# A change to a kernel

A Trainium2 kernel in raw Bass for eight cores. Each change is traced through the code before it is run; then its result is given, and at the end why.

## The inputs

From the reference program:

~~~python
D_MODEL = 1024
BATCH = 16
SEQ = 256
DEPTH = 2
DEC_BATCH = 2
DEC_SEQ = 1024
PAST_LEN = 512
GRID_W = 64
N_MIXERS = 2
N_REC = (DEPTH + 1) // 2
N_ATT = DEPTH // 2
HEAD_DIM = 128
N_HEADS = D_MODEL // HEAD_DIM
N_KV_HEADS = 2
GROUP = N_HEADS // N_KV_HEADS
QKV_DIM = (N_HEADS + 2 * N_KV_HEADS) * HEAD_DIM
ROPE_THETA = 10000.0
Q_BLOCK = 128
D_RNN = D_MODEL
LRU_BLOCKS = 16
LRU_BLOCK_W = D_RNN // LRU_BLOCKS
CONV_W = 4
LRU_C = 8.0
D_FF = 2816
N_SUB = 3
EPS = 1e-6
F32 = jnp.float32
def setup_inputs(seed: int = 0) -> dict:
    key = jax.random.key(seed)
    ks = jax.random.split(key, 26)
    def nrm(k, shape, s):
        return jax.random.normal(k, shape, F32) * s
    u = jax.random.uniform(ks[15], (N_REC, 2, D_RNN), F32, minval=0.9, maxval=0.999)
    a0 = u ** (1.0 / LRU_C)
    lam = jnp.log(a0) - jnp.log1p(-a0)
    return {
        "x_prompt": nrm(ks[0], (BATCH, SEQ, D_MODEL), 1.0),
        "x_sample": nrm(ks[1], (DEC_BATCH, DEC_SEQ, D_MODEL), 1.0),
        "c": nrm(ks[2], (DEC_BATCH, D_MODEL), 1.0),
        "state_lru": nrm(ks[3], (DEC_BATCH, N_REC, 2, D_RNN), 0.5),
        "cache_k": nrm(ks[4], (DEC_BATCH, N_ATT, PAST_LEN, N_KV_HEADS, HEAD_DIM), 1.0),
        "cache_v": nrm(ks[5], (DEC_BATCH, N_ATT, PAST_LEN, N_KV_HEADS, HEAD_DIM), 1.0),
        "c_ctx": nrm(ks[6], (D_MODEL,), 1.0),
        "mod_w": nrm(ks[7], (DEPTH, D_MODEL, N_SUB * 3 * D_MODEL), 0.5 * D_MODEL ** -0.5),
        "mod_b": nrm(ks[8], (DEPTH, N_SUB * 3 * D_MODEL), 0.02),
        "norm_g": 1.0 + nrm(ks[9], (DEPTH, N_SUB, D_MODEL), 0.02),
        "ffn_w_gu": nrm(ks[10], (DEPTH, 2, D_MODEL, 2 * D_FF), D_MODEL ** -0.5),
        "ffn_w_down": nrm(ks[11], (DEPTH, 2, D_FF, D_MODEL), D_FF ** -0.5),
        "lru_w_in": nrm(ks[12], (N_REC, D_MODEL, 2 * D_RNN), D_MODEL ** -0.5),
        "lru_conv_w": nrm(ks[13], (N_REC, CONV_W, D_RNN), CONV_W ** -0.5),
        "lru_conv_b": nrm(ks[14], (N_REC, D_RNN), 0.01),
        "lru_gate_w": nrm(ks[16], (N_REC, 2, 2, LRU_BLOCKS, LRU_BLOCK_W, LRU_BLOCK_W), LRU_BLOCK_W ** -0.5),
        "lru_gate_b": nrm(ks[17], (N_REC, 2, 2, D_RNN), 0.01),
        "lru_lambda": lam,
        "lru_w_out": nrm(ks[18], (N_REC, D_RNN, D_MODEL), D_RNN ** -0.5),
        "att_w_qkv": nrm(ks[19], (N_ATT, D_MODEL, QKV_DIM), D_MODEL ** -0.5),
        "att_q_g": 1.0 + nrm(ks[20], (N_ATT, HEAD_DIM), 0.02),
        "att_k_g": 1.0 + nrm(ks[21], (N_ATT, HEAD_DIM), 0.02),
        "att_w_o": nrm(ks[22], (N_ATT, N_HEADS * HEAD_DIM, D_MODEL), (N_HEADS * HEAD_DIM) ** -0.5),
        "final_g": 1.0 + nrm(ks[23], (D_MODEL,), 0.02),
    }
~~~

## The kernel

This version passes the check below. Parts that the changes do not touch are left out, as marked.

~~~python
import contextlib
import numpy as np
import concourse.bass as bass
import concourse.mybir as mybir
from concourse.bass_utils import run_bass_kernel_spmd
F32 = mybir.dt.float32
BF16 = mybir.dt.bfloat16
ALU = mybir.AluOpType
AF = mybir.ActivationFunctionType
AX = mybir.AxisListType
D = 1024
DC = 8
T = 1024
TT = 2
H = 512
NSEG = 4
SEG = 256
DFF = 2816
FC = 22
HD = 128
# ... lines 21 to 25 left out
SCALE = float(HD) ** -0.5
NUNIT = 13
UNIT = FC * 128
TILE2K = 2048
EARLY = 5
NBANK = 8
N_FFN = [0, 2, 3, 5]
N_LRU, N_ATT, N_FIN = 1, 4, 6
# ... lines 34 to 38 left out
        self.skip = set()
        self.uses = [0] * n
        self.freed = [None] * n
        self.at = {}
    def take(self, key, freed=None, fixed=None, counts=True):
        if fixed is None:
            while self.next % self.n in self.skip:
                self.next += 1
            i = self.next % self.n
            self.next += 1
        else:
            i = fixed
        before = self.freed[i]
        self.at[key] = (i, self.uses[i])
        self.uses[i] += counts
        self.freed[i] = freed
        return i, self.uses[i], before
def build_program():
    nc = bass.Bass("TRN2", target_bir_lowering=False)
    PE, ACT, DVE, POOL, SP = nc.tensor, nc.scalar, nc.vector, nc.gpsimd, nc.sync
    def din(name, shape, dt=F32):
        return nc.dram_tensor(name, list(shape), dt, kind="ExternalInput").ap()
    def dout(name, shape, dt=F32):
        return nc.dram_tensor(name, list(shape), dt, kind="ExternalOutput").ap()
# ... lines 63 to 77 left out
    lru_w_in = din("lru_w_in", [DC, 128, 2048])
# ... lines 79 to 93 left out
    stack = contextlib.ExitStack()
    with stack:
        stack.enter_context(nc.allow_non_contiguous_dma(reason="small strided constant loads"))
        def sem(name):
            return stack.enter_context(nc.semaphore(name))
        def sems(name, n):
            return [sem(f"{name}{i}") for i in range(n)]
        def sb(name, shape, dt, on=None):
            return (on or stack).enter_context(nc.sbuf_tensor("s_" + name, shape, dt))
        full = sems("bank_full", NBANK)
# ... lines 104 to 106 left out
        gw_in = sem("gw_in")
# ... lines 108 to 115 left out
        lam_a = sem("lam_a")
        cond_silu = sem("cond_silu")
        squared = sems("squared", 7)
# ... lines 119 to 125 stand in the diff
        a_at = sem("a_at")
        asq_at = sem("asq_at")
        root_at = sem("root_at")
# ... lines 129 to 140 left out
        mod_at = sem("mod_at")
# ... lines 142 to 145 left out
        x_new = sems("x_new", 6)
        conv_at = sem("conv_at")
        lru_at = sem("lru_at")
# ... lines 149 to 160 left out
        ksq_at = sem("ksq_at")
        kssq_at = sem("kssq_at")
        fin_at = sem("fin_at")
# ... lines 164 to 172 stand in the diff
        stg = [sb(f"stg{i}", [128, 128], F32) for i in range(3)]
        cpack = sb("cpack", [128, 3 * 128], F32)
        ones_f = sb("ones_f", [128, 128], F32)
        ones_b = sb("ones_b", [128, 128], BF16)
        eps_sb = sb("eps_sb", [128, 1], F32)
        qh = sb("qh", [128, 1], F32)
        gw = sb("gw", [128, 4, DC, 128], BF16)
        lw = sb("lw", [128, 4, DC], F32)
        Lc = sb("Lc", [128, 2, DC], F32)
        hgb = sb("hgb", [128, 4, DC], F32)
# ... lines 183 to 185 left out
        modv = sb("modv", [128, 2, 72], F32)
        scs = sb("scs", [128, DC], BF16)
# ... lines 188 to 194 left out
        with contextlib.ExitStack() as es7:
            units += [sb(f"unit{NUNIT - 7}", [128, UNIT], BF16, es7)]
            with contextlib.ExitStack() as es6:
# ... lines 198 to 231 left out
                with contextlib.ExitStack() as es:
                    sb("pad_act0", [128, FC, H], BF16, es)
                    qT = sb("qT", [128, NH, T], BF16, es)
                    kT = sb("kT", [128, NKV, T], BF16, es)
                    qj = sb("qj", [128, HD], F32, es)
                    ssqk = sb("ssqk", [128, 16], F32, es)
# ... lines 238 to 253 stand in the diff
            qs = sb("qs", [128, NH, HD], F32, es)
            qr = [sb(f"qr{k}", [128, NH, HD], BF16, es) for k in range(2)]
# ... lines 256 to 262 stand in the diff
            [("modb0", mod_b[0].rearrange("(c f) -> c f", f=128), 72),
             ("cvec", cvec.rearrange("(c f) -> c f", f=128), 8),
             ("ng", norm_g.rearrange("l s (c f) -> (l s c) f", f=128), 48)],
# ... lines 266 to 284 left out
        modb_sb = [cview("modb0", 72), cview("modb1", 72)]
        ng_sb = cview("ng", 48).rearrange("p (l s c) -> p l s c", l=2, s=3)
        fg_sb = cview("fg", 8)
        h0_sb = cview("h0", 16).rearrange("p (r c) -> p r c", r=2)
# ... lines 289 to 298 left out
        def plan(key, last_use):
            i = min(range(NUNIT), key=lambda u: until[u])
            slot_before[key] = holder[i]
            until[i], holder[i] = last_use, key
            slot_total[i] += 16
            slot_want[key] = (i, slot_total[i])
            loads.append(key)
        def lend(first, key, last_use):
            for i in range(first, NUNIT):
                until[i], holder[i] = last_use, key
# ... lines 309 to 316 stand in the diff
            m0, n, _ = MOD_FFN[f]
            each = 2 if n > 11 else 1
            i = (k - 2 * EARLY - 1) // 3
            at = k > 2 * EARLY and (k - 2 * EARLY - 1) % 3 == 0 and i < 11
            return [m0 + each * i + e for e in range(each)] if at else []
        def mods_down(f, do):
            if f not in MOD_FFN:
                return []
            m0, n, n2 = MOD_FFN[f]
# ... lines 326 to 328 left out
        def plan_ffn(f, st):
            for j in range(EARLY):
                plan(("gu", f, j), (st, 0, last_step[j]))
            for j in range(EARLY, FC):
                plan(("gu", f, j), (st, 0, last_step[j]))
                for k in (last_step[j] - 1, last_step[j]):
                    for m in mods_after(f, k):
                        plan(("mod", m), (st, 0, k))
            for do in range(DC):
                plan(("dn", f, do), (st, 2, do))
                for m in mods_down(f, do):
# ... lines 340 to 352 stand in the diff
        plan_ffn(2, 3)
        lend(NUNIT - 7, "att tiles", (4, 8))
        for n_ in range(6):
            plan(("wq", n_), (4, 5 if n_ < 4 else 1))
# ... lines 357 to 363 stand in the diff
            i, want = slot_want[key]
            return units[i], slot_in[i], want
        def pe_mod(idx):
            slot, s_in, want = slot_view(("mod", idx))
            sv = slot[:, 0:TILE2K].rearrange("p (dc f) -> p dc f", dc=DC)
            b, n, freed = banks.take(("mod", idx), freed=(mod_at, idx + 1))
            if freed:
                PE.wait_ge(*freed)
            PE.wait_ge(s_in, want)
            if idx == 0:
                PE.wait_ge(cond_at, 1)
            for c2 in range(2):
                for dc in range(DC):
                    mm = PE.matmul(ps[b][:, c2:c2 + 1], sv[:, dc, c2 * 128:(c2 + 1) * 128], scs[:, dc:dc + 1],
# ... lines 378 to 383 stand in the diff
                _, _, freed = banks.take(("ss", s, tt), freed=(rstd_at[s], 2 * tt + 1), fixed=b, counts=False)
                if freed:
                    PE.wait_ge(*freed)
                if s == 0 and tt == 0:
                    PE.wait_ge(ones_at, 1)
            i = tt * DC + dc
            PE.wait_ge(squared[s], i + 1)
            PE.matmul(ps[b][:], ones_b[:], (sqx[dc - 4] if s == N_ATT + 1 and tt == 0 and dc >= 4 else sq[i % 4])[:],
                      start=(dc == 0),
                      stop=(dc == DC - 1)).then_inc(sq_summed[s], 1)
        def pe_ffn(f):
# ... lines 395 to 399 left out
            for k, (j, tt) in enumerate(steps):
                key = ("gu", f, j)
                slot, s_in, want = slot_view(key)
                sv = slot[:, 0:TILE2K].rearrange("p (dc g c) -> p dc g c", dc=DC, g=2)
                PE.wait_ge(s_in, want)
                for g in range(2):
# ... lines 406 to 411 left out
                    for dc in range(DC):
                        mm = PE.matmul(ps[b][:], sv[:, dc, g, :], hT[:, dc, half(tt)],
# ... lines 414 to 428 left out
            for tt in range(TT):
                for do in range(DC):
                    key = ("dn", f, do)
                    slot, s_in, want = slot_view(key)
                    sv = slot[:].rearrange("p (fc c) -> p fc c", fc=FC)
# ... lines 434 to 440 left out
                    for fc in range(FC):
                        if fc == FC - 1 and do == 0 and tt == 0:
                            PE.wait_ge(prod_at[f], 2 * FC - 1)
                        mm = PE.matmul(ps[b][:], sv[:, fc, :], act[tt][:, fc, :],
# ... lines 445 to 459 left out
        def pe_y(tc):
            for hf in range(2):
                b, n, freed = banks.take(("y", tc, hf), freed=(y_lo if hf == 0 else y_hi, tc + 1))
                if freed:
                    PE.wait_ge(*freed)
                if hf == 0 and tc % 4 == 0:
                    PE.wait_ge(fin_at, 8 * (tc // 4 + 1))
                for q in range(4):
# ... lines 468 to 552 stand in the diff
                PE.wait_ge(*freed)
            PE.wait_ge(nb_at, 9)
            PE.transpose(ps[b][0:1, 0:128], bm1[:, 0:1], ident[:]).then_inc(full[b], 1)
        def pe_bound_all():
            b, n, freed = banks.take("nb1", freed=(nb_at, 15))
# ... lines 558 to 560 left out
            PE.matmul(ps[b][:, 0:1], ones_f[0:1, :], br1[0:1, 0:1], start=True, stop=True).then_inc(full[b], 1)
        def pe_ckT(g):
# ... lines 563 to 567 left out
            for c in range(4):
                mm = PE.transpose(ps[b][:, c * 128:(c + 1) * 128], ck_sb[:, c, g * HD:(g + 1) * HD], ident[:])
            mm.then_inc(full[b], 1)
        def pe_att():
            s = N_ATT
            def proj(b, tc, col):
                for h2 in range(2):
                    key = ("wq", col * 2 + h2)
                    slot, s_in, want = slot_view(key)
                    sv = slot[:, 0:TILE2K].rearrange("p (dc f) -> p dc f", dc=DC)
                    if tc == 0:
                        PE.wait_ge(s_in, want)
                    for dc in range(DC):
                        mm = PE.matmul(ps[b][:, h2 * 256:(h2 + 1) * 256], hT[:, dc, tc * 128:(tc + 1) * 128],
# ... lines 582 to 766 left out
        def whole(key):
            b, n = banks.at[key]
            return ps[b], full[b], n + 1
# ... lines 770 to 818 left out
        def act_ffn(f):
            s = N_FFN[f]
            for k in range(2 * FC):
# ... lines 822 to 829 left out
                if f == 2 and k == 38:
                    ACT.wait_ge(nb_at, 15)
                    ACT.activation(out=nbias[:], in_=bm1[:, 3:4], func=AF.Sqrt).then_inc(nb_root, 1)
            act_norm(s + 1, 1)
        def act_lru():
# ... lines 835 to 889 stand in the diff
            def q_squares(tc, hf):
                p, s_full, n = whole(("q", tc, hf))
                ACT.wait_ge(s_full, n)
                if hf == 0 and tc >= 2:
                    ACT.wait_ge(rope_at, (tc - 1) * 8)
                for h in range(4):
                    i = tc * 8 + hf * 4 + h
                    ACT.wait_ge(qssq_at, i)
                    ACT.activation(out=qj[:], in_=p[:, h * HD:(h + 1) * HD], func=AF.Square,
                                   accum_out=ssqq[tc % 2][:, hf * 4 + h:hf * 4 + h + 1]).then_inc(qssq_at, 1)
            def q_rstd(tc):
                ACT.wait_ge(qssq_at, 8 * (tc + 1))
                ACT.activation(out=ssqq[tc % 2][:], in_=ssqq[tc % 2][:], func=AF.Ln, bias=eps_sb[:, 0:1],
                               scale=1.0 / HD).then_inc(qrs_at, 1)
                ACT.wait_ge(qrs_at, 2 * tc + 1)
                ACT.activation(out=ssqq[tc % 2][:], in_=ssqq[tc % 2][:], func=AF.Exp, scale=-0.5).then_inc(qrs_at, 1)
# ... lines 906 to 917 left out
            def exps(first, last):
                for i in range(first, last):
                    G, kc = i // KC, i % KC
                    _, s_full, n = whole(("s", i))
# ... lines 922 to 1004 left out
        def dve_mod(idx):
            l, c = idx // 36, idx % 36
            p, s_full, n = whole(("mod", idx))
# ... lines 1008 to 1013 stand in the diff
            DVE.wait_ge(mod_at, l * 36 + k * 12 + 8)
            if s > 0:
                DVE.wait_ge(h_at[s - 1], 16)
            DVE.scalar_tensor_tensor(out=coef[:, 0, :], in0=modv[:, l, base + 8:base + 16], scalar=1.0,
                                     in1=ng_sb[:, l, k, :], op0=ALU.add, op1=ALU.mult).then_inc(coef_at[s], 1)
            DVE.tensor_copy(out=coef[:, 1, :], in_=modv[:, l, base:base + 8]).then_inc(coef_at[s], 1)
        def dve_coef_g(s, gmul):
            l, k = SUB[s]
            base = k * 24
            DVE.wait_ge(mod_at, l * 36 + k * 12 + 12)
            if s > 0:
                DVE.wait_ge(x_new[s - 1], 16)
# ... lines 1026 to 1041 left out
        def dve_fin(tt, dc):
# ... lines 1043 to 1046 left out
            DVE.scalar_tensor_tensor(out=xT[:, dc, half(tt)], in0=xT[:, dc, half(tt)], scalar=fg_sb[:, dc:dc + 1],
                                     in1=rstd[:, half(tt)], op0=ALU.mult, op1=ALU.mult).then_inc(fin_at, 1)
        def dve_resid(s, key, tt, do):
# ... lines 1050 to 1053 left out
            DVE.scalar_tensor_tensor(out=xT[:, do, half(tt)], in0=p[:], scalar=coefg[:, do:do + 1],
                                     in1=xT[:, do, half(tt)], op0=ALU.mult,
                                     op1=ALU.add).then_inc(x_new[s], 1)
        def dve_y(tc):
            p, s_full, n = whole(("y", tc, 1))
            DVE.wait_ge(s_full, n)
            if tc >= 4:
                DVE.wait_ge(y_outs[tc % 4], 16)
            DVE.tensor_copy(out=ytok[tc % 4][:, 512:1024], in_=p[:]).then_inc(y_hi, 1)
        def dve_out(s, key, gmul, lead, f=None):
# ... lines 1064 to 1069 stand in the diff
            for do in range(lead):
                dve_resid(s, key, 1, do)
            if s + 1 < N_FIN:
                dve_coef(s + 1)
            for dc in range(DC):
                if s + 1 < N_FIN:
                    dve_xn(s + 1, 0, dc)
                else:
                    dve_fin(0, dc)
            if f == 2:
                dve_rope_tables()
            for do in range(lead, DC):
                dve_resid(s, key, 1, do)
                if f == 2 and 2 <= do < 4:
                    dve_ckT(do - 2)
                if s + 1 == N_FIN and 3 <= do < 7:
                    dve_y(do - 3)
        def dve_ffn(f):
# ... lines 1088 to 1111 left out
            dve_out(s, ("dn", f), 0.5, 1, f)
        def dve_lru():
            s = N_LRU
# ... lines 1115 to 1187 stand in the diff
            for c in range(4):
                DVE.wait_ge(nb_at, 2 * c)
                DVE.tensor_tensor(out=bs1[:], in0=ck_sb[:, c, :], in1=ck_sb[:, c, :], op=ALU.mult).then_inc(nb_at, 1)
                DVE.wait_ge(nb_at, 2 * c + 1)
                DVE.tensor_reduce(out=bs2[:, 2 * c:2 * c + 2], in_=bs1[:].rearrange("p (a h) -> p a h", h=HD), axis=AX.X,
                                  op=ALU.add).then_inc(nb_at, 1)
            DVE.wait_ge(nb_at, 8)
            DVE.tensor_reduce(out=bm1[:, 0:1], in_=bs2[:], axis=AX.X, op=ALU.max).then_inc(nb_at, 1)
        def dve_bound_largest():
            p, s_full, n = whole("nb0")
            DVE.wait_ge(s_full, n)
            DVE.tensor_reduce(out=br1[:, 0:1], in_=p[0:1, 0:128], axis=AX.X, op=ALU.max).then_inc(nb_at, 1)
        def dve_bound_product():
            DVE.tensor_tensor(out=bs1[:, 0:HD], in0=kg_sb[:], in1=kg_sb[:], op=ALU.mult).then_inc(nb_at, 1)
            DVE.tensor_tensor(out=bs1[:, HD:2 * HD], in0=qg_sb[:], in1=qg_sb[:], op=ALU.mult).then_inc(nb_at, 1)
# ... lines 1203 to 1449 left out
        def pool_key_squares():
            for tc in range(8):
# ... lines 1452 to 1454 left out
                if tc == 0:
                    POOL.wait_ge(x_new[N_ATT - 1], 8)
                POOL.tensor_tensor(out=ksq[:, tc % 4, :], in0=kvst[:, tc, 0:256], in1=kvst[:, tc, 0:256],
                                   op=ALU.mult).then_inc(ksq_at, 1)
        def pool_program():
            POOL.wait_ge(xtok_in[5], 16)
            for key in loads:
                i, _ = slot_want[key]
                un, s_in = units[i], slot_in[i]
                if slot_before[key] is not None:
                    for w in slot_done[slot_before[key]]:
                        POOL.wait_ge(*w)
                kind = key[0]
                if kind == "mod":
                    POOL.dma_start(out=un[:, 0:TILE2K], in_=mod_w[key[1] // 36, key[1] % 36]).then_inc(s_in, 16)
                elif kind == "gu":
# ... lines 1471 to 1478 stand in the diff
                    POOL.dma_start(out=un[:, 0:TILE2K], in_=lru_w_out[key[1]]).then_inc(s_in, 16)
                else:
                    POOL.dma_start(out=un[:, 0:TILE2K], in_=att_w_o[key[1]]).then_inc(s_in, 16)
                if key == ("gu", 0, 12):
                    POOL.dma_start(out=gw[:].rearrange("p a dc j -> p (a dc j)"), in_=lru_gate_w).then_inc(gw_in, 16)
                if key == ("wq", 5):
                    POOL.wait_ge(prod_at[2], 2 * FC)
# ... lines 1486 to 1489 left out
        def sp_program():
# ... lines 1491 to 1493 left out
            SP.dma_start(out=st_out, in_=st_tok[0:8, :]).then_inc(st_outs, 16)
# ... lines 1495 to 1530 left out
def kernel(x_prompt, x_sample, c, state_lru, cache_k, cache_v, c_ctx, mod_w, mod_b, norm_g,
# ... lines 1532 to 1538 left out
    lay = lambda a, shape, order, out: f(f(a).reshape(shape).transpose(order)).reshape(out)
    gates = np.zeros((2, 64, 4, DC, 2, 64), np.float32)
    for hb in range(2):
        gates[hb, :, :, :, hb, :] = f(lru_gate_w).reshape(4, DC, 2, 64, 64)[:, :, hb].transpose(2, 0, 1, 3)
    gates = gates.reshape(128, 4 * DC * 128)
    shared = dict(mod_w=lay(mod_w, (2, 8, 128, 36, 256), (0, 3, 2, 1, 4), (2, 36, 128, TILE2K)),
# ... lines 1545 to 1551 stand in the diff
                  att_w_qkv=lay(att_w_qkv, (8, 128, 6, 256), (2, 1, 0, 3), (6, 128, TILE2K)),
                  att_q_g=f(att_q_g), att_k_g=f(att_k_g),
                  att_w_o=lay(att_w_o, (8, 128, 4, 256), (2, 1, 0, 3), (4, 128, TILE2K)), final_g=f(final_g),
# ... lines 1555 to 1557 left out
    for core in range(8):
# ... lines 1559 to 1594 left out
    for core in range(8):
# ... lines 1596 to 1609 left out
~~~

## The check

Each version is built for the chip and then run in the instruction-level simulator with its race detector on. The run must end, and the outputs must be finite and agree with the reference within bounds. A version can fail by a data race, a semaphore race, a deadlock, NaN or inf, wrong values, a read of memory that it has not written, or a refusal by the build. The simulator fills memory that was never written with NaN and refuses most reads of bytes that still belong to an earlier tile.

## Change 1, to the kernel above

~~~diff
--- before.py
+++ after.py
@@ -119,7 +119,6 @@
         rstd_at = sems("rstd_at", 7)
         h_at = sems("h_at", 7)
         silu_at = sems("silu_at", 4)
-        xb_at = sem("xb_at")
         gy_at = sem("gy_at")
         xcb_at = sem("xcb_at")
         gate_at = sem("gate_at")
@@ -164,9 +163,8 @@
         y_hi = sem("y_hi")
         xT = sb("xT", [128, DC, T], F32)
         hT = sb("hT", [128, DC, T], BF16)
-        ps_s = [stack.enter_context(nc.psum_tensor(f"pss{i}", [128, 1024], F32)) for i in range(2)]
-        ps = [ps_s[i // 2][:, (i % 2) * 512:(i % 2 + 1) * 512] for i in range(4)] + \
-             [stack.enter_context(nc.psum_tensor(f"ps{i}", [128, 512], F32))[:] for i in range(4, NBANK)]
+        ps_s = [stack.enter_context(nc.psum_tensor(f"pss{i}", [128, 1024], F32)) for i in range(4)]
+        ps = [ps_s[i // 2][:, (i % 2) * 512:(i % 2 + 1) * 512] for i in range(NBANK)]
         ident = sb("ident", [128, 128], F32)
         ident_b = sb("ident_b", [128, 128], BF16)
         link_sb = sb("link", [128, 1], F32)
@@ -238,16 +236,16 @@
                     ssqq = [sb(f"ssqq{k}", [128, NH], F32, es) for k in range(2)]
                     rc = sb("rc", [128, 8], F32, es)
             with contextlib.ExitStack() as es:
-                xb = [sb(f"xb{k}", [128, T], F32, es) for k in range(3)]
-                gy = [sb(f"gy{k}", [128, T], F32, es) for k in range(3)]
+                gy = [sb(f"gy{k}", [128, T], F32, es) for k in range(4)]
                 xc = [sb(f"xc{k}", [128, T], F32, es) for k in range(2)]
+                tm = [sb("tm0", [128, 2, T], F32, es)]
                 sb("pad_units6", [128, 6 * UNIT - 16 * T], BF16, es)
                 yT = sb("yT", [128, DC, T], BF16, es)
                 st_sb = sb("st_sb", [128, DC, 8], F32, es)
                 xcb = [sb(f"xcb{k}", [128, T], BF16, es) for k in range(2)]
-                ra = [[sb(f"ra{k}{d}", [128, T], F32, es) for d in range(2)] for k in range(2)]
-                iu = [[sb(f"iu{k}{d}", [128, T], F32, es) for d in range(2)] for k in range(2)]
-                tm1 = [sb(f"tm{k}", [128, T], F32, es) for k in range(2)]
+                ra = [sb(f"ra{k}", [128, 2, T], F32, es) for k in range(2)]
+                iu = [sb(f"iu{k}", [128, 2, T], F32, es) for k in range(2)]
+                tm += [sb("tm1", [128, 2, T], F32, es)]
         with contextlib.ExitStack() as es:
             kvst = sb("kvst", [128, 8, 512], F32, es)
             qo = sb("qo", [128, NH, HD], F32, es)
@@ -256,7 +254,7 @@
             PT = [sb(f"PT{k}", [128, 1024], BF16, es) for k in range(3)]
             osc = [sb(f"osc{k}", [128, 8, HD], BF16, es) for k in range(2)]
         oT = hT
-        st_tok = tm1[0]
+        st_tok = tm[1][:, 0, :]
         def half(tt):
             return slice(tt * H, (tt + 1) * H)
         stg_specs = [
@@ -309,8 +307,8 @@
         steps = [(j, tt) for tt in range(TT) for j in range(EARLY)] + \
                 [(j, tt) for j in range(EARLY, FC) for tt in range(TT)]
         last_step = {j: k for k, (j, _) in enumerate(steps)}
-        MOD_FFN = {0: (8, 11, 5), 1: (36, 11, 1), 2: (48, 22, 2)}
-        MOD_AT_LRU = [24, 26, 28, 30, 32, 34, 35, 36, 36]
+        MOD_FFN = {0: (8, 11, 1), 2: (48, 22, 2)}
+        MOD_AT_LRU = [20, 22, 25, 29, 33, 36, 40, 44, 48]
         def mods_after(f, k):
             if f not in MOD_FFN:
                 return []
@@ -340,13 +338,15 @@
                     plan(("mod", m), (st, 1, do))
         plan_ffn(0, 0)
         lend(NUNIT - 6, "lru tiles", (1, 8))
-        for dc in range(2):
-            plan(("win", dc), (1, dc))
+        for key in (("wix", 0), ("wig", 0), ("wig", 2), ("wig", 1)):
+            plan(key, (1, -1))
         for dc in range(DC):
-            if 2 <= dc + 1 < DC:
-                plan(("win", dc + 1), (1, dc))
+            if dc + 1 < DC:
+                plan(("wix", dc + 1), (1, dc))
             for m in range(MOD_AT_LRU[dc], MOD_AT_LRU[dc + 1]):
                 plan(("mod", m), (1, dc))
+            if dc + 3 < DC:
+                plan(("wig", dc + 3), (1, dc))
         for q in range(4):
             plan(("wlo", q), (1, 10))
         plan_ffn(1, 2)
@@ -357,7 +357,8 @@
         for q in range(4):
             plan(("wo", q), (4, 10))
         plan_ffn(3, 5)
-        slot_done = {"lru tiles": [(lru_at, 13 * DC)],
+        LRU_STEP, CONV_STEP = 9, 7
+        slot_done = {"lru tiles": [(lru_at, LRU_STEP * DC)],
                      "att tiles": [(kv_out, 256), (oT_at, 8)]}
         banks = Ring(NBANK)
         def slot_view(key):
@@ -378,6 +379,21 @@
                                    start=(dc == 0), stop=(dc == DC - 1))
             mm.then_inc(full[b], 1)
             slot_done[("mod", idx)] = [(full[b], n)]
+        def pe_mods(m0, m1, bank):
+            for idx in range(m0, m1):
+                slot, s_in, want = slot_view(("mod", idx))
+                sv = slot[:, 0:TILE2K].rearrange("p (dc f) -> p dc f", dc=DC)
+                _, n, freed = banks.take(("mod", idx), freed=(mod_at, m1), fixed=bank)
+                if idx == m0 and freed:
+                    PE.wait_ge(*freed)
+                PE.wait_ge(s_in, want)
+                for c2 in range(2):
+                    c = (idx - m0) * 2 + c2
+                    for dc in range(DC):
+                        mm = PE.matmul(ps[bank][:, c:c + 1], sv[:, dc, c2 * 128:(c2 + 1) * 128], scs[:, dc:dc + 1],
+                                       start=(dc == 0), stop=(dc == DC - 1))
+                mm.then_inc(full[bank], 1)
+                slot_done[("mod", idx)] = [(full[bank], n)]
         def pe_sumsq(s, tt, dc):
             b = (2 if s == N_ATT + 1 else 6) + tt
             if dc == 0:
@@ -468,85 +484,106 @@
                     mm = PE.transpose(ps[b][:, q * 128:(q + 1) * 128], xT[:, hf * 4 + q, tc * 128:(tc + 1) * 128],
                                       ident[:])
                 mm.then_inc(full[b], 1)
-        def pe_proj(s, name, src, src_at):
+        def take_pair(key, b0, freed):
+            _, _, before = banks.take((key, "low"), freed=freed, fixed=b0, counts=False)
+            if before:
+                PE.wait_ge(*before)
+            b, n, before = banks.take(key, freed=freed, fixed=b0 + 1)
+            if before:
+                PE.wait_ge(*before)
+            return b, n
+        def pe_lru():
+            s = N_LRU
+            def inproj(dc, g):
+                key = ("wix" if g == 0 else "wig", dc)
+                slot, s_in, want = slot_view(key)
+                sv = slot[:, 0:1024].rearrange("p (dc c) -> p dc c", dc=DC)
+                PE.wait_ge(s_in, want)
+                if g == 0:
+                    b, n = take_pair(("x", dc), 0, (conv_at, CONV_STEP * (dc + 1)))
+                else:
+                    b, n = take_pair(("gy", dc), 6 if dc % 2 == 0 and dc > 0 else 2, (gy_at, dc + 1))
+                slot_done[key] = [(full[b], n)]
+                for tt in range(TT):
+                    if dc == 0 and g == 0:
+                        PE.wait_ge(h_at[s], 8 * (tt + 1))
+                    for d2 in range(DC):
+                        mm = PE.matmul(ps[b - 1 + tt][:], sv[:, d2, :], hT[:, d2, half(tt)],
+                                       start=(d2 == 0), stop=(d2 == DC - 1))
+                mm.then_inc(full[b], 1)
+            def gates(dc):
+                for ab in range(4):
+                    i = dc * 4 + ab
+                    b, n = take_pair(("gate", i), 4 + 2 * (ab % 2), (gate_at, i + 1))
+                    if ab == 0:
+                        PE.wait_ge(xcb_at, dc + 1)
+                        if dc == 0:
+                            PE.wait_ge(gw_in, 16)
+                    for tt in range(TT):
+                        mm = PE.matmul(ps[b - 1 + tt][:], gw[:, ab, dc, :], xcb[dc % 2][:, half(tt)],
+                                       start=True, stop=True)
+                    mm.then_inc(full[b], 1)
+            pe_sumsq(s, 1, 7)
+            banks.skip.clear()
+            inproj(0, 0)
+            for dc in (0, 2, 1):
+                inproj(dc, 1)
+            for dc in range(DC):
+                gates(dc)
+                if dc + 1 < DC:
+                    inproj(dc + 1, 0)
+                pe_mods(MOD_AT_LRU[dc], MOD_AT_LRU[dc + 1], 4)
+                if dc + 3 < DC:
+                    inproj(dc + 3, 1)
+            pe_lru_out()
+        def pe_lru_out():
+            s, AHEAD = N_LRU, 6
             banks.skip.update((6, 7))
-            for tt in range(TT):
-                for do in range(DC):
-                    key = (name, do // 2)
-                    slot, s_in, want = slot_view(key)
-                    sv = slot[:, 0:TILE2K].rearrange("p (dc f) -> p dc f", dc=DC)
+            tiles = {}
+            def part(tt, do, rows):
+                key = ("wlo", do // 2)
+                slot, s_in, want = slot_view(key)
+                sv = slot[:, 0:TILE2K].rearrange("p (dc f) -> p dc f", dc=DC)
+                if rows[0] == 0:
                     if tt == 0 and do % 2 == 0:
                         PE.wait_ge(s_in, want)
-                    if tt == 0 and do == 0:
-                        PE.wait_ge(*src_at)
-                    b, n, freed = banks.take((name, do, tt), freed=(x_new[s], tt * DC + do + 1))
+                    b, n, freed = banks.take(("wlo", do, tt), freed=(x_new[s], tt * DC + do + 1))
+                    tiles[tt, do] = b, n
                     if freed:
                         PE.wait_ge(*freed)
-                    for d2 in range(DC):
-                        mm = PE.matmul(ps[b][:], sv[:, d2, (do % 2) * 128:(do % 2 + 1) * 128], src[:, d2, half(tt)],
-                                       start=(d2 == 0), stop=(d2 == DC - 1))
+                b, n = tiles[tt, do]
+                for d2 in rows:
+                    mm = PE.matmul(ps[b][:], sv[:, d2, (do % 2) * 128:(do % 2 + 1) * 128], yT[:, d2, half(tt)],
+                                   start=(d2 == 0), stop=(d2 == DC - 1))
+                if rows[-1] == DC - 1:
                     mm.then_inc(full[b], 1)
-                    if tt == 1 and do % 2 == 1:
-                        slot_done[key] = [(full[b], n)]
-                    if do >= 2:
-                        pe_sumsq(s + 1, tt, do - 2)
-                    elif tt > 0:
-                        pe_sumsq(s + 1, 0, 6 + do)
-        def pe_lru():
-            s = N_LRU
-            def inproj(dc, tts):
-                key = ("win", dc)
-                slot, s_in, want = slot_view(key)
-                sv = slot[:, 0:TILE2K].rearrange("p (dc g c) -> p dc g c", dc=DC, g=2)
-                PE.wait_ge(s_in, want)
-                for tt in tts:
-                    if dc == 0:
-                        PE.wait_ge(h_at[s], 8 * (tt + 1))
-                    for g in range(2):
-                        b, n, freed = banks.take(("win", dc, g, tt),
-                                                 freed=(xb_at if g == 0 else gy_at, dc * TT + tt + 1))
-                        if freed:
-                            PE.wait_ge(*freed)
-                        for d2 in range(DC):
-                            mm = PE.matmul(ps[b][:], sv[:, d2, g, :], hT[:, d2, half(tt)],
-                                           start=(d2 == 0), stop=(d2 == DC - 1))
-                        mm.then_inc(full[b], 1)
-                slot_done[key] = [(full[b], n)]
-            def gates(dc):
-                for ab in range(4):
-                    for tt in range(TT):
-                        i = (dc * 4 + ab) * TT + tt
-                        b, n, freed = banks.take(("gate", i), freed=(gate_at, i + 1))
-                        if freed:
-                            PE.wait_ge(*freed)
-                        if ab == 0 and tt == 0:
-                            PE.wait_ge(xcb_at, dc + 1)
-                            if dc == 0:
-                                PE.wait_ge(gw_in, 16)
-                        PE.matmul(ps[b][:], gw[:, ab, dc, :], xcb[dc % 2][:, half(tt)],
-                                  start=True, stop=True).then_inc(full[b], 1)
-            inproj(0, [0])
-            pe_sumsq(s, 1, 7)
-            inproj(1, [0])
-            banks.skip.clear()
-            inproj(0, [1])
-            inproj(1, [1])
-            for dc in range(DC):
-                if 2 <= dc + 1 < DC:
-                    inproj(dc + 1, [0, 1])
-                gates(dc)
-                for idx in range(MOD_AT_LRU[dc], MOD_AT_LRU[dc + 1]):
-                    pe_mod(idx)
+                if tt == 1 and do % 2 == 1:
+                    slot_done[key] = [(full[b], n)]
+            PE.wait_ge(lru_at, LRU_STEP * (DC - 1))
+            for do in range(AHEAD):
+                part(0, do, range(DC - 1))
+            PE.wait_ge(lru_at, LRU_STEP * DC - 1)
+            for do in range(AHEAD):
+                part(0, do, [DC - 1])
+            for do in range(AHEAD, DC):
+                part(0, do, range(DC))
+                pe_sumsq(s + 1, 0, do - AHEAD)
             for hf in range(2):
                 b, n, freed = banks.take(("st", hf), freed=(sttok_at, hf + 1))
                 if freed:
                     PE.wait_ge(*freed)
-                if hf == 0:
-                    PE.wait_ge(lru_at, 13 * DC)
                 for q in range(4):
                     mm = PE.transpose(ps[b][0:8, q * 128:(q + 1) * 128], st_sb[:, hf * 4 + q, :], ident[:])
                 mm.then_inc(full[b], 1)
-            pe_proj(s, "wlo", yT, (lru_at, 13 * DC))
+            PE.wait_ge(lru_at, LRU_STEP * DC)
+            for dc in range(2, 6):
+                pe_sumsq(s + 1, 0, dc)
+            for do in range(DC):
+                part(1, do, range(DC))
+                if do < 2:
+                    pe_sumsq(s + 1, 0, 6 + do)
+                else:
+                    pe_sumsq(s + 1, 1, do - 2)
         def pe_bound_keys():
             b, n, freed = banks.take("nb0", freed=(nb_at, 10))
             if freed:
@@ -835,55 +872,43 @@
             s = N_LRU
             for dc in range(DC):
                 act_apply(s, 1, dc)
-            def stage_a(dc):
-                for tt in range(TT):
-                    p, s_full, n = whole(("win", dc, 0, tt))
-                    ACT.wait_ge(s_full, n)
-                    if dc >= 3 and tt == 0:
-                        ACT.wait_ge(lru_at, 13 * (dc - 3) + 5)
-                    ACT.activation(out=xb[dc % 3][:, half(tt)], in_=p[:], func=AF.Copy).then_inc(xb_at, 1)
-                for tt in range(TT):
-                    p, s_full, n = whole(("win", dc, 1, tt))
-                    ACT.wait_ge(s_full, n)
-                    if dc >= 3 and tt == 0:
-                        ACT.wait_ge(lru_at, 13 * (dc - 2))
-                    ACT.activation(out=gy[dc % 3][:, half(tt)], in_=p[:], func=AF.Gelu_apprx_tanh).then_inc(gy_at, 1)
-            def stage_a2(dc):
+            def pair(key):
+                b, n = banks.at[key]
+                return ps_s[b // 2], full[b], n + 1
+            def gelu(dc):
+                p, s_full, n = pair(("gy", dc))
+                ACT.wait_ge(s_full, n)
+                if dc >= 4:
+                    ACT.wait_ge(lru_at, LRU_STEP * (dc - 3))
+                ACT.activation(out=gy[dc % 4][:], in_=p[:], func=AF.Gelu_apprx_tanh).then_inc(gy_at, 1)
+            gelu(0)
+            for dc in range(DC):
                 k = dc % 2
-                ACT.wait_ge(conv_at, 8 * (dc + 1))
+                for n_ in range(dc + 1, min(dc + 3, DC)) if dc % 2 == 0 else ():
+                    gelu(n_)
+                ACT.wait_ge(conv_at, CONV_STEP * (dc + 1))
                 if dc >= 2:
-                    p, s_full, n = whole(("gate", (dc - 2) * 8 + 7))
+                    _, s_full, n = pair(("gate", (dc - 2) * 4 + 3))
                     ACT.wait_ge(s_full, n)
                 ACT.activation(out=xcb[k][:], in_=xc[k][:], func=AF.Copy).then_inc(xcb_at, 1)
                 for d in range(2):
                     for gi in range(2):
-                        dst = (ra if gi == 0 else iu)[k][d]
-                        for tt in range(TT):
-                            i = (dc * 4 + d * 2 + gi) * TT + tt
-                            p, s_full, n = whole(("gate", i))
-                            ACT.wait_ge(s_full, n)
-                            if dc >= 2 and tt == 0:
-                                ACT.wait_ge(lru_at, 13 * (dc - 1))
-                            ACT.activation(out=dst[:, half(tt)], in_=p[:], func=AF.Tanh,
-                                           bias=hgb[:, d * 2 + gi, dc:dc + 1], scale=0.5).then_inc(gate_at, 1)
+                        i = dc * 4 + d * 2 + gi
+                        p, s_full, n = pair(("gate", i))
+                        ACT.wait_ge(s_full, n)
+                        if dc >= 2 and d == 0 and gi == 0:
+                            ACT.wait_ge(lru_at, LRU_STEP * (dc - 1))
+                        ACT.activation(out=(ra if gi == 0 else iu)[k][:, d, :], in_=p[:], func=AF.Tanh,
+                                       bias=hgb[:, d * 2 + gi, dc:dc + 1], scale=0.5).then_inc(gate_at, 1)
                 for d in range(2):
-                    ACT.wait_ge(gate_at, dc * 8 + d * 4 + 2)
-                    ACT.activation(out=ra[k][d][:], in_=ra[k][d][:], func=AF.Exp, bias=Lc[:, d, dc:dc + 1],
+                    ACT.wait_ge(gate_at, dc * 4 + d * 2 + 1)
+                    ACT.activation(out=ra[k][:, d, :], in_=ra[k][:, d, :], func=AF.Exp, bias=Lc[:, d, dc:dc + 1],
                                    scale=Lc[:, d, dc:dc + 1]).then_inc(a_at, 1)
-                for d in range(2):
-                    tm = xb[dc % 3] if d == 0 else tm1[k]
-                    ACT.wait_ge(a_at, dc * 2 + d + 1)
-                    ACT.activation(out=tm[:], in_=ra[k][d][:], func=AF.Square).then_inc(asq_at, 1)
-                for d in range(2):
-                    tm = xb[dc % 3] if d == 0 else tm1[k]
-                    ACT.wait_ge(asq_at, dc * 2 + d + 1)
-                    ACT.activation(out=tm[:], in_=tm[:], func=AF.Sqrt, bias=qh[:, 0:1],
-                                   scale=-0.25).then_inc(root_at, 1)
-            stage_a(0)
-            for dc in range(DC):
-                if dc + 1 < DC:
-                    stage_a(dc + 1)
-                stage_a2(dc)
+                ACT.wait_ge(a_at, dc * 2 + 2)
+                ACT.activation(out=tm[k][:], in_=ra[k][:], func=AF.Square).then_inc(asq_at, 1)
+                ACT.wait_ge(asq_at, dc + 1)
+                ACT.activation(out=tm[k][:], in_=tm[k][:], func=AF.Sqrt, bias=qh[:, 0:1],
+                               scale=-0.25).then_inc(root_at, 1)
             act_norm(s + 1, 2)
         def act_att():
             s = N_ATT
@@ -1008,6 +1033,12 @@
             DVE.wait_ge(s_full, n)
             DVE.tensor_tensor(out=modv[:, l, c * 2:(c + 1) * 2], in0=p[:, 0:2],
                               in1=modb_sb[l][:, c * 2:(c + 1) * 2], op=ALU.add).then_inc(mod_at, 1)
+        def dve_mods(m0, m1):
+            l, c = m0 // 36, m0 % 36
+            p, s_full, n = whole(("mod", m1 - 1))
+            DVE.wait_ge(s_full, n)
+            DVE.tensor_tensor(out=modv[:, l, c * 2:(c + m1 - m0) * 2], in0=p[:, 0:(m1 - m0) * 2],
+                              in1=modb_sb[l][:, c * 2:(c + m1 - m0) * 2], op=ALU.add).then_inc(mod_at, m1 - m0)
         def dve_coef(s):
             l, k = SUB[s]
             base = k * 24
@@ -1064,6 +1095,8 @@
             dve_coef_g(s, gmul)
             for do in range(DC):
                 dve_resid(s, key, 0, do)
+                if s == N_LRU and do == DC - 1:
+                    dve_states()
                 if f is not None:
                     for m in mods_down(f, do):
                         dve_mod(m)
@@ -1115,73 +1148,70 @@
             for dc in range(DC):
                 dve_xn(s, 1, dc)
             def conv(dc):
-                X, C = xb[dc % 3], xc[dc % 2]
+                b, n = banks.at[("x", dc)]
+                X, C = ps_s[b // 2], xc[dc % 2]
                 x3 = X[:].rearrange("p (s c) -> p s c", s=NSEG)
                 c3 = C[:].rearrange("p (s c) -> p s c", s=NSEG)
                 taps = [
                     (c3[:, :, 1:SEG], x3[:, :, 0:SEG - 1], convw_sb[:, 0, dc:dc + 1]),
                     (c3[:, :, 0:SEG - 1], x3[:, :, 1:SEG], convw_sb[:, 2, dc:dc + 1]),
                     (c3[:, :, 0:SEG - 2], x3[:, :, 2:SEG], convw_sb[:, 3, dc:dc + 1]),
-                    (c3[:, 1:NSEG, 0], x3[:, 0:NSEG - 1, SEG - 1], lw[:, 0, dc:dc + 1]),
-                    (c3[:, 0:NSEG - 1, SEG - 1], x3[:, 1:NSEG, 0], lw[:, 2, dc:dc + 1]),
-                    (c3[:, 0:NSEG - 1, SEG - 1], x3[:, 1:NSEG, 1], lw[:, 3, dc:dc + 1]),
-                    (c3[:, 0:NSEG - 1, SEG - 2], x3[:, 1:NSEG, 0], lw[:, 3, dc:dc + 1]),
+                    (c3[:, 1:NSEG, 0:1], x3[:, 0:NSEG - 1, SEG - 1:SEG], lw[:, 0, dc:dc + 1]),
+                    (c3[:, 0:NSEG - 1, SEG - 1:SEG], x3[:, 1:NSEG, 0:1], lw[:, 2, dc:dc + 1]),
+                    (c3[:, 0:NSEG - 1, SEG - 2:SEG], x3[:, 1:NSEG, 0:2], lw[:, 3, dc:dc + 1]),
                 ]
-                DVE.wait_ge(xb_at, 2 * (dc + 1))
+                DVE.wait_ge(full[b], n + 1)
                 if dc >= 2:
                     DVE.wait_ge(xcb_at, dc - 1)
                 DVE.tensor_scalar(out=C[:], in0=X[:], scalar1=convw_sb[:, 1, dc:dc + 1],
                                   scalar2=convb_sb[:, dc:dc + 1], op0=ALU.mult, op1=ALU.add).then_inc(conv_at, 1)
                 for i, (o, x, w) in enumerate(taps):
-                    DVE.wait_ge(conv_at, 8 * dc + i + 1)
+                    DVE.wait_ge(conv_at, CONV_STEP * dc + i + 1)
                     DVE.scalar_tensor_tensor(out=o, in0=x, scalar=w, in1=o, op0=ALU.mult,
                                              op1=ALU.add).then_inc(conv_at, 1)
+            def by_segment(tile, first, step, n):
+                a = tile[:]
+                return bass.AP(a.tensor, a.offset + first, [a.ap[0], [step, 2], [SEG, n]])
             def scans(dc):
                 k = dc % 2
-                C, G = xc[k], gy[dc % 3]
-                base = 13 * dc
-                for d in range(2):
-                    A, U = ra[k][d], iu[k][d]
-                    tm = xb[dc % 3] if d == 0 else tm1[k]
-                    n0 = base + 5 * d
-                    a3 = A[:].rearrange("p (s c) -> p s c", s=NSEG)
-                    u3 = U[:].rearrange("p (s c) -> p s c", s=NSEG)
-                    st = st_sb[:, dc, :].rearrange("p (s r) -> p s r", r=2)[:, :, d]
-                    DVE.wait_ge(root_at, dc * 2 + d + 1)
-                    DVE.tensor_tensor(out=tm[:], in0=tm[:], in1=C[:], op=ALU.mult).then_inc(lru_at, 1)
-                    DVE.wait_ge(lru_at, n0 + 1)
-                    DVE.scalar_tensor_tensor(out=U[:], in0=U[:], scalar=1.0, in1=tm[:], op0=ALU.add,
-                                             op1=ALU.mult).then_inc(lru_at, 1)
-                    edge = a3[:, 1:NSEG, 0] if d == 0 else a3[:, 0:NSEG - 1, SEG - 1]
-                    DVE.tensor_scalar_mul(out=edge, in0=edge, scalar1=link_sb[:, 0:1]).then_inc(lru_at, 1)
-                    DVE.wait_ge(lru_at, n0 + 3)
-                    if d == 0:
-                        DVE.tensor_tensor_scan(out=U[:], data0=A[:], data1=U[:], initial=h0_sb[:, 0, dc:dc + 1],
-                                               op0=ALU.mult, op1=ALU.add).then_inc(lru_at, 1)
-                    else:
-                        DVE.tensor_tensor_scan(out=U[:, ::-1], data0=A[:, ::-1], data1=U[:, ::-1],
-                                               initial=h0_sb[:, 1, dc:dc + 1], op0=ALU.mult,
-                                               op1=ALU.add).then_inc(lru_at, 1)
-                    DVE.wait_ge(lru_at, n0 + 4)
-                    DVE.tensor_copy(out=st, in_=u3[:, :, SEG - 1] if d == 0 else u3[:, :, 0]).then_inc(lru_at, 1)
-                DVE.tensor_tensor(out=iu[k][0][:], in0=iu[k][0][:], in1=iu[k][1][:], op=ALU.add).then_inc(lru_at, 1)
-                DVE.wait_ge(lru_at, base + 11)
-                DVE.wait_ge(gy_at, 2 * (dc + 1))
+                A, U, M, C, G = ra[k], iu[k], tm[k], xc[k], gy[dc % 4]
+                base = LRU_STEP * dc
+                DVE.wait_ge(root_at, dc + 1)
+                DVE.tensor_tensor(out=M[:], in0=M[:], in1=C[:].unsqueeze(1).broadcast_to([128, 2, T]),
+                                  op=ALU.mult).then_inc(lru_at, 1)
+                edge = by_segment(A, SEG, T - 1, NSEG - 1)
+                DVE.tensor_scalar_mul(out=edge, in0=edge, scalar1=link_sb[:, 0:1]).then_inc(lru_at, 1)
+                DVE.wait_ge(lru_at, base + 1)
+                DVE.scalar_tensor_tensor(out=U[:], in0=U[:], scalar=1.0, in1=M[:], op0=ALU.add,
+                                         op1=ALU.mult).then_inc(lru_at, 1)
+                DVE.wait_ge(lru_at, base + 3)
+                DVE.tensor_tensor_scan(out=U[:, 0, :], data0=A[:, 0, :], data1=U[:, 0, :], initial=h0_sb[:, 0, dc:dc + 1],
+                                       op0=ALU.mult, op1=ALU.add).then_inc(lru_at, 1)
+                DVE.tensor_tensor_scan(out=U[:, 1, ::-1], data0=A[:, 1, ::-1], data1=U[:, 1, ::-1],
+                                       initial=h0_sb[:, 1, dc:dc + 1], op0=ALU.mult, op1=ALU.add).then_inc(lru_at, 1)
+                DVE.wait_ge(lru_at, base + 5)
+                DVE.tensor_copy(out=st_sb[:, dc, :].rearrange("p (s r) -> p r s", r=2),
+                                in_=by_segment(U, SEG - 1, T - SEG + 1, NSEG)).then_inc(lru_at, 1)
+                DVE.wait_ge(lru_at, base + 6)
+                DVE.tensor_tensor(out=U[:, 0, :], in0=U[:, 0, :], in1=U[:, 1, :], op=ALU.add).then_inc(lru_at, 1)
+                DVE.wait_ge(lru_at, base + 7)
+                DVE.wait_ge(gy_at, dc + 1)
                 for tt in range(TT):
-                    DVE.tensor_tensor(out=yT[:, dc, half(tt)], in0=iu[k][0][:, half(tt)], in1=G[:, half(tt)],
+                    DVE.tensor_tensor(out=yT[:, dc, half(tt)], in0=U[:, 0, half(tt)], in1=G[:, half(tt)],
                                       op=ALU.mult).then_inc(lru_at, 1)
             conv(0)
             for dc in range(DC):
                 if dc + 1 < DC:
                     conv(dc + 1)
-                for idx in range(MOD_AT_LRU[dc], MOD_AT_LRU[dc + 1]):
-                    dve_mod(idx)
+                dve_mods(MOD_AT_LRU[dc], MOD_AT_LRU[dc + 1])
                 scans(dc)
+            dve_out(s, ("wlo",), 1.0, 2)
+        def dve_states():
+            DVE.wait_ge(lru_at, LRU_STEP * DC)
             for hf in range(2):
                 p, s_full, n = whole(("st", hf))
                 DVE.wait_ge(s_full, n)
                 DVE.tensor_copy(out=st_tok[0:8, hf * 512:(hf + 1) * 512], in_=p[0:8, :]).then_inc(sttok_at, 1)
-            dve_out(s, ("wlo",), 1.0, 2)
         def dve_bound_cached():
             DVE.wait_ge(ck_in, 16)
             DVE.wait_ge(attc_in, 80)
@@ -1471,8 +1501,10 @@
                     POOL.dma_start(out=un[:, 0:TILE2K], in_=w_gu[key[1] // 2, key[1] % 2, key[2]]).then_inc(s_in, 16)
                 elif kind == "dn":
                     POOL.dma_start(out=un[:], in_=w_down[key[1] // 2, key[1] % 2, key[2]]).then_inc(s_in, 16)
-                elif kind == "win":
-                    POOL.dma_start(out=un[:, 0:TILE2K], in_=lru_w_in[key[1]]).then_inc(s_in, 16)
+                elif kind == "wix":
+                    POOL.dma_start(out=un[:, 0:1024], in_=lru_w_in[key[1], :, 0:1024]).then_inc(s_in, 16)
+                elif kind == "wig":
+                    POOL.dma_start(out=un[:, 0:1024], in_=lru_w_in[key[1], :, 1024:2048]).then_inc(s_in, 16)
                 elif kind == "wq":
                     POOL.dma_start(out=un[:, 0:TILE2K], in_=att_w_qkv[key[1]]).then_inc(s_in, 16)
                 elif kind == "wlo":
@@ -1545,7 +1577,7 @@
                   mod_b=f(mod_b), norm_g=f(norm_g),
                   ffn_w_gu=lay(ffn_w_gu, (2, 2, 8, 128, 2, FC, 128), (0, 1, 5, 3, 2, 4, 6), (2, 2, FC, 128, TILE2K)),
                   ffn_w_down=lay(ffn_w_down, (2, 2, FC, 128, 8, 128), (0, 1, 4, 3, 2, 5), (2, 2, DC, 128, UNIT)),
-                  lru_w_in=lay(lru_w_in, (8, 128, 2, 8, 128), (3, 1, 0, 2, 4), (DC, 128, 2048)),
+                  lru_w_in=lay(lru_w_in, (8, 128, 2, 8, 128), (3, 1, 2, 0, 4), (DC, 128, 2048)),
                   lru_conv_w=f(lru_conv_w), lru_conv_b=f(lru_conv_b), lru_gate_w=gates,
                   lru_gate_b=f(lru_gate_b), lru_lambda=f(lru_lambda),
                   lru_w_out=lay(lru_w_out, (8, 128, 4, 256), (2, 1, 0, 3), (4, 128, TILE2K)),
~~~

### Trace

1. The hunks, in order.
 - `xb_at` goes.
 - PSUM becomes four [128,1024] F32 tensors, with `ps[i]` as halves.
 - The LRU tiles become four `gy`, two `xc`, `tm` of [128,2,T], and `ra`/`iu` of [128,2,T].
 - `st_tok` is `tm[1][:, 0, :]`.
 - `MOD_FFN`/`MOD_AT_LRU` are re-split.
 - Load keys `wix`/`wig` replace `win`.
 - `LRU_STEP`=9 and `CONV_STEP`=7 are added.
 - `pe_mods` uses bank 4.
 - `take_pair`, a new `pe_lru` and `pe_lru_out` replace `pe_proj`.
 - The ACT loop works on pairs.
 - `dve_mods`, `dve_states`, `conv` from PSUM, and merged `scans` are added.
 - POOL loads half rows, and the host layout of `lru_w_in` changes.

2. Space. The lent part was xb 12 + gy 12 + xc 8 = 32 KiB and is now gy 16 + xc 8 + tm0 8 = 32 KiB. The pad stays 6*5632-32768 = 1024 bytes, so the borrowed part still ends at six units. Behind it ra 16 + iu 16 + tm 8 = 40 KiB, as before, and `st_tok` keeps its address. PSUM is 4 x 4 KiB = 16 KiB, each half one bank.

3. Modulations. FFN 0 does 8..18 and one more, 19. The LRU does 20..47 and FFN 2 starts at 48. `dve_coef(1)` needs 12+8 = 20, met in FFN 0. `dve_coef_g(1)` needs 24 and `dve_coef(2)` 32, both after the LRU loop. Groups are 20-22, 22-25, 25-29, 29-33, 33-36, 36-40, 40-44, 44-48; none crosses 36, so `l, c = m0 // 36, m0 % 36` is right. The single `then_inc(mod_at, m1 - m0)` adds up to 4. The Trainium skill's overview says compute semaphores go by 1, and every other engine increment printed is 1. Whether a larger count is refused is not shown; this stays a small risk. Values reached are 22, 25, ..., 48, all waits by `>=`.

4. Bank 4. `pe_mods` takes it with `fixed=bank` and waits at `idx == m0` on the gate's `(gate_at, dc*4+3)` left by ab=2. The next gate takes low bank 4 with `(mod_at, m1)`. Mods count on `full[4]`, gates on `full[5]`; `counts=False` for the low half keeps uses[4] equal to the real increments. Each column group has its own start, which clears bits and not the data of finished columns, as the PSUM page states.

5. Pairs 2 and 6. PE order is gy0 (2,3), gy2 (6,7), gy1 (2,3), while ACT order is gelu 0, 1, 2. gy2 waits for `rstd_at[1]` 1 and 3, after sumsq is issued. gy1 waits for `gy_at` 1, from gelu(0). gates(0) ab=1 wants pair 6, freed at `gy_at` 3; ACT does gelu(1) and gelu(2) before its gates. Middle: gy4 is issued after gates(1) and read at dc=2 ahead of gates(2), whose ab=1 waits for 5. gy5 at PE dc=2 waits for 4, given at ACT dc=2. End: gy7 at PE dc=4 waits for `gy_at` 6, given by gelu(5) at ACT dc=4; gelu(7) comes at dc=6. No cycle.

6. Buffer reuse. `gy[dc % 4]` waits `LRU_STEP * (dc - 3)`: gelu(4) at ACT dc=2 waits for 9, the end of scans(0). scans(0) needs `root_at` 1 and conv(1), neither behind ACT dc=2. `ra`, `iu`, `tm` of dc wait on `LRU_STEP * (dc - 1)`, the end of scans(dc-2). `xc` waits `xcb_at` dc-1, and its scans reader comes earlier on DVE, with later instructions waiting on its increment.

7. Conv. One `tensor_scalar` plus six taps is 7 = CONV_STEP. The merged tap sends next-segment 0:2 to SEG-2:SEG, which equals the two removed ones. X is the only PSUM input. Pair 0 is refilled only after `conv_at` 7(dc+1).

8. Scans. Increments: M 1, edge 2, U 3, scans 4 and 5, states 6, sum 7, two products 8 and 9 = LRU_STEP. Does `wait base + 1` after the edge op really mean M? Both come from the Vector queue, which the skill's PSUM page calls strict FIFO, so M's increment is first. Edge addresses: 256+256j, and 256+1023 = 1279 = 1024+255, then +256: right for both directions. States: 255+256s, and 255+769 = 1024, then 256s: right. The edge write to A follows Square and Sqrt through `root_at` dc+1. Is the last `iu` tanh covered by `root_at`? ACT is FIFO and tanh precedes Sqrt there, so yes.

9. Loads. Order is wix0, wig0, wig2, wig1, then per dc wix(dc+1), mods, wig(dc+3), equal to PE's consumption order. Units 0..6 serve them. At dc=2 six loads replace two holders of dc=0 and four of dc=1, all consumed earlier. The wlo loads at (1,10) also find holders earlier than (1,8). Host layout (3,1,2,0,4) gives p, g, dc, c, matching columns 0:1024 and 1024:2048.

10. Output projection. Wait 63 covers yT rows 0..6. Six partial groups lie in six different banks 0..5, so no start clears another. Wait 71 = 63+8 is the first-half product of dc=7, and wait 72 precedes tt=1. do=6,7 reuse banks on `x_new[1]` 1, 2. The transposes take banks freed by `x_new` 3, 4, and st_sb is final at 69. `dve_states` follows resid do=7; part(1,4) needs `sttok_at` 1, after `x_new` 8. sumsq order is 0,1 then 2..5, 6,7, then tt=1 0..5, leaving lead 2 as before. Banks 6 and 7 are released by `(gate_at, 32)`.

11. Is the deleted `pe_proj` needed by attention? It skips banks 6,7 while its sumsq for `N_ATT + 1` would use 2 and 3, which it would also hand out. That suggests attention has its own code; the lines are left out. The same goes for whatever orders the `st_tok` DMA against FFN 1; its address has not moved.

12. `st_tok` is rewritten only after lru_at 72, and M's last read at base+3 precedes that. SP reads it through `st_tok[0:8, :]`, valid on a view.

13. Nothing found fails. The riskiest access is the hand-built edge view with the early `base + 1` wait, closed by FIFO order and `DVE.wait_ge(lru_at, base + 3)` ahead of the scans. Remaining doubt is a builder refusal of the increment by up to 4 or of the `bass.AP` call, and unseen users of renamed objects. The forecast is a pass.

Verdict before the run: it passes the check (chance of passing: 77 in 100).

### Result

The version passed the check. It also gave the right result on a Trainium2 chip.

## Why change 1 passed

A near version failed with a data race:

~~~text
PsumBankConflict: PSUM bank conflict (core 0): DVE READ(pss2) and the earlier PE WRITE(pss2) both use PSUM bank 4, partitions 0-31, and nothing orders them: the earlier instruction is PE instruction #2011 and engine DVE is only synchronized with PE instructions through #1979.
Prior Instruction I-2424 :  PE Matmult out=[dt.float32@pss2_set+7:[[1024, 128], [1, 1]]] in=[dt.bfloat16@s_scs_set+7:[[8, 128], [1, 1]], dt.bfloat16@s_unit2_set+1920:[[2816, 128], [1, 128]]] start_tensor_calc=False stop_tensor_calc=True tile_size=(128, 128) tile_position=(0, 0)  update:S[bank_full4]++1
[cut]
~~~

From that version to this one (the hunks that bear on the fault; 7 others are left out):

~~~diff
--- before.py
+++ after.py
@@ -309,5 +309,5 @@
         last_step = {j: k for k, (j, _) in enumerate(steps)}
         MOD_FFN = {0: (8, 11, 1), 2: (48, 22, 2)}
-        MOD_AT_LRU = [20, 23, 26, 30, 34, 38, 42, 45, 48]
+        MOD_AT_LRU = [20, 22, 25, 29, 33, 36, 40, 44, 48]
         def mods_after(f, k):
             if f not in MOD_FFN:
@@ -1035,10 +1034,9 @@
             DVE.tensor_tensor(out=modv[:, l, c * 2:(c + 1) * 2], in0=p[:, 0:2],
                               in1=modb_sb[l][:, c * 2:(c + 1) * 2], op=ALU.add).then_inc(mod_at, 1)
-        def dve_mods(m0, m1, first):
+        def dve_mods(m0, m1):
             l, c = m0 // 36, m0 % 36
-            p, _, _ = whole(("mod", m0))
-            _, s_full, n = whole(("mod", m1 - 1))
+            p, s_full, n = whole(("mod", m1 - 1))
             DVE.wait_ge(s_full, n)
-            DVE.tensor_tensor(out=modv[:, l, c * 2:(c + m1 - m0) * 2], in0=p[:, (m0 - first) * 2:(m1 - first) * 2],
+            DVE.tensor_tensor(out=modv[:, l, c * 2:(c + m1 - m0) * 2], in0=p[:, 0:(m1 - m0) * 2],
                               in1=modb_sb[l][:, c * 2:(c + m1 - m0) * 2], op=ALU.add).then_inc(mod_at, m1 - m0)
         def dve_coef(s):
@@ -1206,11 +1204,6 @@
                 if dc + 1 < DC:
                     conv(dc + 1)
+                dve_mods(MOD_AT_LRU[dc], MOD_AT_LRU[dc + 1])
                 scans(dc)
-                m0, m1 = MOD_AT_LRU[dc], MOD_AT_LRU[dc + 1]
-                if m0 < 36 < m1:
-                    dve_mods(m0, 36, m0)
-                    dve_mods(36, m1, m0)
-                else:
-                    dve_mods(m0, m1, m0)
             dve_out(s, ("wlo",), 1.0, 2)
         def dve_states():
~~~

The place most easily broken is PSUM bank 4, where `pe_mods` writes up to four modulations into one bank that the Vector engine then reads.

The PSUM page gives the rule: two engines may not access one bank and quadrant at the same time, even at disjoint columns.

The passing version waits with `whole(("mod", m1 - 1))`, so DVE reads after the group's last matmul. The groups meet at 36 ("33, 36, 40"), so one read per group stays within one layer. The next gate write waits for `(mod_at, m1)`.

In the near version the group 34 to 37 crossed 36. `dve_mods(m0, 36, m0)` waited only for modulation 35 and read bank 4 while 36 and 37 could still be written.

The message fits. The write to `pss2` column 7 is column (37-34)*2+1, and weight offset 1920 is 7*256+128, the last matmul of a modulation. #2011 minus #1979 is 32, two modulations of 16 matmuls. The printed part of the message does not name the DVE instruction, but only `pe_mods` writes column 7 of this bank as a single column, and of the DVE reads of its groups only the split one, which waits for modulation 35, stops two modulations short of the group's last write. The new boundaries remove that split.

The trace in hindsight. The forecast was right. Step 3 decided it by listing the groups and noting that "none crosses 36". It used this for the index `l, c = m0 // 36, m0 % 36`, not for the bank.

Step 4 closed the return direction, the gate waiting for `(mod_at, m1)`. No step quoted the wait `whole(("mod", m1 - 1))` that keeps DVE off bank 4 until PE has finished, and step 13 ranked the edge view as riskiest.

Step 11 rested on left-out lines, and step 3's modulation 19 on the unprinted end of `mods_down`.

The result settles the doubts about `then_inc(mod_at, m1 - m0)` and the `bass.AP` call: both were accepted, and the chip gave the right result.

To carry over. When several matmul results are packed into one PSUM bank and quadrant and read by another engine, check that every read, a partial one included, waits for the last write there, not only for the columns it reads, or that the writes after it wait for that read.
